# A change to a kernel

A Trainium2 kernel in Tile. Each change is traced through the code before it is run; then its result is given, and at the end why.

## The inputs

From the reference program:

~~~python
D_MODEL = 1024
BATCH = 1
SEQ = 256
DEPTH = 2
HEAD_DIM = 64
A_HEADS = 6
B_HEADS = 5
C_HEADS = 5
MIX_WIDTH = (A_HEADS + B_HEADS + C_HEADS) * HEAD_DIM
DILATED_PATTERNS = ((128, 1), (512, 4), (2048, 16))
MLA_Q_RANK = 256
MLA_KV_RANK = 128
MLA_NOPE_DIM = 64
MLA_ROPE_DIM = 32
MLA_V_DIM = HEAD_DIM
IDX_HEADS = 8
IDX_DIM = 64
IDX_ROPE_DIM = 32
TOPK_MAX = 256
D_FF = 2816
MACARON_WEIGHT = 0.5
N_BUCKETS = 32
MAX_DISTANCE = 128
ROPE_THETA = 10000.0
QBLOCK = 128
RMS_EPS = 1e-6
N_MOD = 9
NEG_INF = -1e30
IN_SPLITS = (A_HEADS * HEAD_DIM, A_HEADS * HEAD_DIM, A_HEADS * HEAD_DIM,
             MLA_Q_RANK, MLA_KV_RANK, MLA_ROPE_DIM,
             C_HEADS * HEAD_DIM, C_HEADS * HEAD_DIM, C_HEADS * HEAD_DIM,
             IDX_HEADS * IDX_DIM, IDX_DIM, IDX_HEADS)
IN_WIDTH = sum(IN_SPLITS)
kernel_name = 'hybrid_dilated_mla_dsa_macaron_adaln'
~~~

The reference program's inputs, by name, type and shape:

~~~text
x: float32 [1, 256, 1024]
c: float32 [1, 1024]
positions: int32 [1, 256]
rel_bias: float32 [32, 11]
ada_w: float32 [2, 1024, 9216]
ada_b: float32 [2, 9216]
norm_ffn1: float32 [2, 1024]
ffn1_w_gu: float32 [2, 1024, 5632]
ffn1_w_down: float32 [2, 2816, 1024]
norm_mix: float32 [2, 1024]
w_in: float32 [2, 1024, 3112]
mla_q_norm: float32 [2, 256]
mla_w_uq: float32 [2, 256, 480]
mla_kv_norm: float32 [2, 128]
mla_w_ukv: float32 [2, 128, 640]
idx_k_norm: float32 [2, 64]
w_out: float32 [2, 1024, 1024]
norm_ffn2: float32 [2, 1024]
ffn2_w_gu: float32 [2, 1024, 5632]
ffn2_w_down: float32 [2, 2816, 1024]
final_norm: float32 [1024]
~~~

## The kernel

This version passes the check below. Parts that the changes do not touch are left out, as marked.

~~~python
from contextlib import ExitStack
import numpy as np
import concourse.bass as bass
import concourse.tile as tile
from concourse import mybir
from concourse._compat import with_exitstack
from concourse.masks import make_identity
F32 = mybir.dt.float32
F32R = mybir.dt.float32r
I32 = mybir.dt.int32
AF = mybir.ActivationFunctionType
ALU = mybir.AluOpType
PSUM = bass.MemoryType.PSUM
DRAM = bass.MemoryType.DRAM
P = 128
DEPTH = 2
D = 1024
KD = D // P
T = 256
NT = T // P
DFF = 2816
NB = DFF // 256
# ... lines 23 to 28 stand in the diff
QA, KA, VA, CQ, CKV, KR, QC, KC, VC, IQ, IK, IW = (
    0, 384, 768, 1152, 1408, 1536, 1568, 1888, 2208, 2528, 3040, 3104)
# ... lines 31 to 36 stand in the diff
            0.0010000000474974513, 0.000562341301701963, 0.0003162277571391314, 0.00017782794020604342]
BUCKET_FIRST = [0, 1, 2, 3, 4, 5, 6, 7, 8, 9, 10, 11, 12, 13, 14, 15,
                16, 19, 21, 24, 27, 31, 35, 40, 46, 52, 59, 67, 77, 87, 99, 113]
def ada_unit(l, v, i):
    return ("kc", "ada_w", l, (2 * i, 2 * i + 2), [(v * D, D)])
def gu_unit(name, l, b, side):
    if b == 0:
        return ("kc", name, l, (4 * side, 4 * side + 4), [(0, 256), (DFF, 256)])
    return ("ck", name, l, (0, KD), [(side * DFF + b * 256, 256)])
def dn_unit(name, l, b):
    return ("kc", name, l, (2 * b, 2 * b + 2), [(0, D)])
def win_unit(l, kind, ks, segs):
# ... lines 49 to 69 stand in the diff
    w = w[ks[0] * P:ks[1] * P]
    w = np.concatenate([w[:, c:c + n] for c, n in segs], axis=1)
    nk = ks[1] - ks[0]
    if kind == "kc":
        return w.reshape(nk, P, -1).transpose(1, 0, 2).reshape(P, -1)
    return w.reshape(nk, P, -1, P).transpose(1, 2, 0, 3).reshape(P, -1)
def g1_units(l):
    segs = [(CQ, 384), (IK, 64), (KR, 32), (IW, 8)]
    return [win_unit(l, "kc", (0, 4), segs), win_unit(l, "kc", (4, 8), segs)]
def g2_units(l):
# ... lines 80 to 88 left out
class Stream:
    def __init__(self):
        self.units = []
    def add(self, u):
# ... lines 93 to 95 left out
@with_exitstack
def trunk(ctx, tc, stream, x, cols, rows, positions, rel_bias, ada_b, final_norm, onehot, addc, inv, out, order):
    nc = tc.nc
    V, S, G, PE, SY = nc.vector, nc.scalar, nc.gpsimd, nc.tensor, nc.sync
    cst = ctx.enter_context(tc.tile_pool(name="cst", bufs=1))
    wk = ctx.enter_context(tc.tile_pool(name="wk", bufs=2))
    ps = ctx.enter_context(tc.tile_pool(name="ps", bufs=4, space=PSUM))
    dr = ctx.enter_context(tc.tile_pool(name="dr", bufs=1, space=DRAM))
    off = [0]
    cnt = [0]
# ... lines 106 to 128 stand in the diff
        return ps.tile([P, 512], F32, tag="A", name=nm("pa"))
    def mm3(o, a, b, asl, bsl, first, last):
        ah, al = a
        bh, bl = b
        PE.matmul(o, ah[asl], bh[bsl], start=first, stop=False)
        PE.matmul(o, ah[asl], bl[bsl], start=False, stop=False)
        PE.matmul(o, al[asl], bh[bsl], start=False, stop=last)
# ... lines 136 to 144 stand in the diff
    invt = cst.tile([P, 16], F32, name="invt")
    SY.dma_start(invt, bass.AP(tensor=inv.tensor, offset=inv.offset, ap=[[0, P], [1, 16]]))
    ident = cst.tile([P, P], F32, name="ident")
# ... lines 148 to 155 stand in the diff
    V.memset(mhalf, -0.5)
    invn = cst.tile([P, 3], F32, name="invn")
    for i, w in enumerate((256, 128, 64)):
        V.memset(invn[:, i:i + 1], 1.0 / w)
    cond = cst.tile([P, KD], F32, name="cond")
    S.activation(cond, colt[:, 0:8], AF.Silu)
    def rsqrt(dst, src):
        G.tensor_tensor(dst, src, mhalf[:, :src.shape[1]], op=ALU.pow)
    cosf = cst.tile([P, NT, 32], F32, name="cosf")
    sinf = cst.tile([P, NT, 32], F32, name="sinf")
    def rope_tables():
        pos = cst.tile([P, NT], F32, name="pos")
        V.tensor_copy(pos, pos_i)
        a = cst.tile([P, NT, 16], F32, name="rt_a")
        k = cst.tile([P, NT, 16], F32, name="rt_k")
        kh = cst.tile([P, NT, 16], F32, name="rt_kh")
        kl = cst.tile([P, NT, 16], F32, name="rt_kl")
        for t in range(NT):
            V.tensor_scalar(a[:, t], invt, pos[:, t:t + 1], None, op0=ALU.mult)
        magic = 1.5 * 2.0 ** 23
        two_pi = 2.0 * np.pi
        def bits(v, n):
            e = np.floor(np.log2(abs(v)))
            q = 2.0 ** (e - n + 1)
            return float(np.round(v / q) * q)
        c1 = bits(two_pi, 11)
        c2 = bits(two_pi - c1, 11)
        c3 = float(np.float32(two_pi - c1 - c2))
        V.tensor_scalar(k, a, 1.0 / two_pi, None, op0=ALU.mult)
        V.tensor_scalar(k, k, magic, None, op0=ALU.add)
        V.tensor_scalar(k, k, -magic, None, op0=ALU.add)
        V.tensor_scalar(kh, k, 1.0 / 4096.0, None, op0=ALU.mult)
        V.tensor_scalar(kh, kh, magic, None, op0=ALU.add)
        V.tensor_scalar(kh, kh, -magic, None, op0=ALU.add)
        V.tensor_scalar(kh, kh, 4096.0, None, op0=ALU.mult)
        V.tensor_sub(kl, k, kh)
        for m, c in ((kh, c1), (kl, c1), (kh, c2), (kl, c2), (k, c3)):
            V.scalar_tensor_tensor(a, m, -c, a, op0=ALU.mult, op1=ALU.add)
        lim = 3.1415925
        V.tensor_scalar(a, a, lim, -lim, op0=ALU.min, op1=ALU.max)
        V.tensor_scalar(k, a, -1.0, None, op0=ALU.mult)
        V.tensor_tensor(kl, a, k, op=ALU.max)
        V.tensor_scalar(kl, kl, -1.0, float(np.pi / 2), op0=ALU.mult, op1=ALU.add)
        S.activation(sinf[:, :, 16:32], a, AF.Sin)
# ... lines 200 to 230 stand in the diff
                PE.matmul(p, flip, s[:, j * 512:(j + 1) * 512], start=True, stop=True)
                V.tensor_copy(biasm[:, 4 * q + 2 * j:4 * q + 2 * j + 2, :], p.rearrange("p (h j) -> p h j", h=2))
    class Ada:
        def __init__(self, l, v):
            self.l, self.v, self.i = l, v, 0
# ... lines 236 to 249 stand in the diff
        def finish(self):
            l, v, acc = self.l, self.v, self.acc
            if v in (G1, G2, G3):
                hi, lo = split(acc)
                g = wk.tile([P, D], F32, tag="gate", name=nm("gate"), bufs=1)
                for j in range(2):
                    p = psB()
                    js = slice(j * 512, (j + 1) * 512)
                    PE.matmul(p, ones_r, hi[:, js], start=True, stop=False)
                    PE.matmul(p, ones_r, lo[:, js], start=False, stop=True)
                    S.activation(g[:, js], p, AF.Copy, scale=(1.0 if v == G2 else 0.5))
                mods[l, v] = g
# ... lines 262 to 275 stand in the diff
        def __init__(self, jobs, parts):
            self.q = [Ada(*j) for j in jobs]
            self.n = 4 * len(jobs)
            self.parts, self.i = parts, 0
        def run(self):
            for _ in range(spread(self.n, self.parts, self.i)):
                self.q[0].step()
                if self.q[0].i == 4:
                    self.q.pop(0)
            self.i += 1
    def rstd_of(t, z):
        ss = wk.tile([P, 4], F32, tag="ss", name=nm("ss"), bufs=4)
        for j in range(2):
            js = slice(j * 512, (j + 1) * 512)
            S.activation(z[:, js], h[t][:, js], AF.Square, scale=1.0 / 32.0, accum_out=ss[:, j:j + 1])
# ... lines 291 to 297 stand in the diff
        for j in range(2):
            js = slice(j * 512, (j + 1) * 512)
            if j == 0:
                V.tensor_scalar(z[:, js], h[t][:, js], r, None, op0=ALU.mult)
            else:
                S.activation(z[:, js], h[t][:, js], AF.Copy, scale=r)
            p = psB()
# ... lines 305 to 315 stand in the diff
                    S.activation(o, pp[j][:, c * P:(c + 1) * P], AF.Identity, bias=sh[:, k:k + 1], scale=a[:, k:k + 1])
            zz = z[:, j * 512:(j + 1) * 512].rearrange("p (c t) -> p c t", c=4)
# ... lines 318 to 345 stand in the diff
    def ffn(l, wgu, wdn, nT, norm_fns, jobs, gate_v, first=False):
        acc = [[None, None], [None, None]]
        skew = 2
        gu_units_, dn_units_, act = {}, {}, {}
        def get_gu(b):
            if b not in gu_units_:
                gg = split_unit(load(gu_unit(wgu, l, b, 0)), 2048)
                uu = split_unit(load(gu_unit(wgu, l, b, 1)), 2048)
                gu_units_[b] = (gg, uu)
            return gu_units_[b]
        def gu_mm(p, f):
            gg, uu = get_gu(f // 2)
            for w, o in ((gg[f % 2], 0), (uu[f % 2], 256)):
                for k in range(KD):
                    mm3(p[:, o:o + T], w, (nT[0][:, k], nT[1][:, k]), (slice(None), slice(k * P, (k + 1) * P)),
                        slice(None), k == 0, k == KD - 1)
        def gu_rows(t):
            p = psB()
            ws = [w for side in get_gu(0) for w in side]
            for k in range(KD):
                a = [n[:, k, t * P:(t + 1) * P] for n in nT]
                cs = slice((k % 2) * 512, (k % 2 + 1) * 512)
                mm3(p, a, ws[k // 2], slice(None), (slice(None), cs), k == 0, k == KD - 1)
            sil = wk.tile([P, T], F32, tag="sil", name=nm("sil"))
            S.activation(sil, p[:, 0:256], AF.Silu)
            pr = wk.tile([P, T], F32, tag="pr", name=nm("pr"))
            V.tensor_tensor(pr, sil, p[:, 256:512], op=ALU.mult)
            return pr
        def gu_act(p, f):
            sil = wk.tile([P, T], F32, tag="sil", name=nm("sil"))
            S.activation(sil, p[:, 0:256], AF.Silu)
            pr = wk.tile([P, T], F32, tag="pr", name=nm("pr"))
            V.tensor_tensor(pr, sil, p[:, 256:512], op=ALU.mult)
            ch = chunk_tile()
# ... lines 380 to 388 stand in the diff
        for f in range(2):
            p = psB()
            for t in range(NT):
                PE.transpose(p[:, t * P:(t + 1) * P], pr[t][:, f * P:(f + 1) * P], ident)
            act[f] = chunk_tile()
            S.copy(act[f][0], p[:, 0:T])
            V.tensor_sub(act[f][1], p[:, 0:T], act[f][0].bitcast(F32))
        for b in range(NB):
            get_gu(b)
            for f in (2 * b, 2 * b + 1):
# ... lines 399 to 420 stand in the diff
        t1 = ta[:, 0:32 * g].rearrange("p (g d) -> p g d", g=g)
        t2 = tb[:, 0:32 * g].rearrange("p (g d) -> p g d", g=g)
        V.tensor_tensor(t1, xv, cosf[:, t, None, :].to_broadcast([P, g, 32]), op=ALU.mult)
        V.tensor_tensor(t2[:, :, 0:16], xv[:, :, 16:32], sinf[:, t, None, 0:16].to_broadcast([P, g, 16]), op=ALU.mult)
        V.tensor_tensor(t2[:, :, 16:32], xv[:, :, 0:16], sinf[:, t, None, 16:32].to_broadcast([P, g, 16]), op=ALU.mult)
        V.tensor_add(xv, t1, t2)
    def mixer(l, nT, norm_fns, jobs):
        sl = slice(None)
        gains = wk.tile([P, 448], F32, tag="gains", name=nm("gains"), bufs=1)
        SY.dma_start(gains, bass.AP(tensor=rows.tensor, offset=rows.offset + l * 448, ap=[[0, P], [1, 448]]))
        def tok_proj(p, t, ws, w0, width):
            k = 0
            nk = sum(n for _, n in ws)
            for w, n in ws:
                for i in range(n):
                    a = (nT[0][:, k, t * P:(t + 1) * P], nT[1][:, k, t * P:(t + 1) * P])
                    wv = w0(i)
                    PE.matmul(p, a[0], w[0][:, wv], start=(k == 0), stop=False)
                    PE.matmul(p, a[0], w[1][:, wv], start=False, stop=False)
                    PE.matmul(p, a[1], w[0][:, wv], start=False, stop=(k == nk - 1))
                    k += 1
        def kc_split(units):
            ws = []
            for u in units:
                n = unit_len(u)
                nk = u[3][1] - u[3][0]
                for w in split_unit(load(u), n):
                    ws.append((w, nk // 2))
            return ws, n // nk
        def tok_full(t, units_ws, width):
            p = psA()
            tok_proj(p[:, 0:width], t, units_ws, lambda i: slice(i * width, (i + 1) * width), width)
# ... lines 453 to 458 left out
        for t in range(NT):
            p = tok_full(t, w1, wd1)
            st = wk.tile([P, 12], F32, tag="st", name=nm("st"), bufs=2)
            cc = wk.tile([P, 488], F32, tag="cc", name=nm("cc"), bufs=2)
            for i, (a, b) in enumerate(((0, 256), (256, 384), (384, 448))):
                S.activation(cc[:, a:b], p[:, a:b], AF.Square, accum_out=st[:, i:i + 1])
            V.tensor_tensor(st[:, 3:6], st[:, 0:3], invn, op=ALU.mult)
            V.tensor_scalar(st[:, 6:9], st[:, 3:6], EPS, None, op0=ALU.add)
            rsqrt(st[:, 9:12], st[:, 6:9])
            for i, (a, b) in enumerate(((0, 256), (256, 384), (384, 448))):
                V.scalar_tensor_tensor(cc[:, a:b], p[:, a:b], st[:, 9 + i:10 + i], gains[:, a:b],
                                       op0=ALU.mult, op1=ALU.mult)
            S.copy(cc[:, 448:480], p[:, 448:480])
# ... lines 472 to 478 stand in the diff
        tok = []
        for t in range(NT):
            tk = wk.tile([P, D], F32, tag="tok", name=nm("iqq"))
            p = tok_full(t, w2, wd2)
# ... lines 483 to 491 stand in the diff
            for i in range(3):
                PE.transpose(p[:, i * P:(i + 1) * P], cqk[t][:, i * P:(i + 1) * P], ident)
# ... lines 494 to 500 stand in the diff
                PE.transpose(p[:, i * P:(i + 1) * P], tok[t][:, i * P:(i + 1) * P], ident)
            S.copy(iqT[:, :, t * P:(t + 1) * P], p.rearrange("p (c t) -> p c t", c=4))
        work = wk.tile([P, 384], F32, tag="work", name=nm("work"), bufs=1)
        msk = wk.tile([P, 384], F32R, tag="msk", name=nm("msk"), bufs=1)
        causal = biasm[:, nbias - 1, :]
        for hh in range(IDXH):
            hs = slice((hh % 2) * 64, (hh % 2) * 64 + 64)
# ... lines 508 to 514 stand in the diff
                V.scalar_tensor_tensor(work[:, a:b], rel[:, a:b], cqk[t][:, 480 + hh:481 + hh],
                                       other if hh == 0 else work[:, a:b], op0=ALU.mult, op1=ALU.add)
        m8 = wk.tile([P, 2, 8], F32, tag="m8", name=nm("m8"), bufs=1)
        for r in range(TOPK // 8):
            for t, (a, b) in enumerate(((0, 128), (128, 384))):
# ... lines 520 to 540 stand in the diff
        def wchunk(p, w, c0):
            for k in range(KD):
# ... lines 543 to 549 stand in the diff
            cw += split_unit(load(u), 2048)
        qkC = qk_tiles()
        for i in range(5):
            p = psA()
            wchunk(p, cw[i], 0)
            if i < 2:
                S.activation(qkC[i], p[:, 0:256], AF.Copy, scale=0.125)
                continue
            for half in range(2):
                src = p[half * 64:half * 64 + 64, 0:256]
                s = 2 * i + half
                if s < CH:
                    S.activation(qkC[s // 2][(s % 2) * 64:(s % 2) * 64 + 64, :], src, AF.Copy, scale=0.125)
                else:
# ... lines 564 to 570 stand in the diff
            tok_proj(p[:, 128:320], t, cv, lambda i: slice(i * 192, (i + 1) * 192), 192)
            S.copy(vC[:, t, 0:320], p[:, 0:320])
        otok = []
        def head(qT, kT, v, hv, bias, use_mask, hout):
            p = psB()
            PE.matmul(p[:, 0:128], qT[:, 0:128], kT[:, 0:128], start=True, stop=not use_mask)
            if use_mask:
                PE.matmul(p[:, 0:128], identr, msk[:, 0:128], start=False, stop=True)
            PE.matmul(p[:, 128:384], qT[:, 128:256], kT[:, 0:256], start=True, stop=not use_mask)
            if use_mask:
                PE.matmul(p[:, 128:384], identr, msk[:, 128:384], start=False, stop=True)
            neg = wk.tile([P, 384], F32, tag="neg", name=nm("neg"), bufs=2)
            sm = wk.tile([P, 6], F32, tag="sm", name=nm("sm"), bufs=4)
            for t, (a, b) in enumerate(((0, 128), (128, 384))):
                V.tensor_tensor_reduce(out=neg[:, a:b], in0=p[:, a:b], in1=bias[:, 128:256] if t == 0 else bias,
                                       op0=ALU.add, op1=ALU.min, scale=-1.0, scalar=3.0e38, accum_out=sm[:, t:t + 1])
            pe = wk.tile([P, 384], F32, tag="pe", name=nm("pe"), bufs=2)
            for t, (a, b) in enumerate(((0, 128), (128, 384))):
                S.activation(pe[:, a:b], neg[:, a:b], AF.Exp, bias=sm[:, t:t + 1], scale=-1.0,
                             accum_out=sm[:, 2 + t:3 + t])
            V.reciprocal(sm[:, 4:6], sm[:, 2:4])
            pt = psB()
            for i in range(3):
                PE.transpose(pt[:, i * P:(i + 1) * P], pe[:, i * P:(i + 1) * P], ident)
            pT = wk.tile([P, 384], F32, tag="pT", name=nm("pT"), bufs=2)
# ... lines 596 to 599 left out
            hv = slice(hv * HD, (hv + 1) * HD)
            PE.matmul(p[:, 384:448], pT[:, 0:128], v[:, 0, hv], start=True, stop=True)
            PE.matmul(p[:, 448:512], pT[:, 128:256], v[:, 0, hv], start=True, stop=False)
            PE.matmul(p[:, 448:512], pT[:, 256:384], v[:, 1, hv], start=False, stop=True)
            if not otok:
                for t in range(NT):
                    otok.append(wk.tile([P, D], F32, tag="tok", name=nm("otok")))
            for t in range(NT):
                V.tensor_scalar(otok[t][:, hout * HD:(hout + 1) * HD], p[:, 384 + t * HD:448 + t * HD],
                                sm[:, 4 + t:5 + t], None, op0=ALU.mult)
        qkB = []
        for hh in range(BH):
            p = psB()
# ... lines 613 to 625 stand in the diff
            S.activation(qkA[j], p[:, 0:256], AF.Copy, scale=0.125)
            V.tensor_copy(qkA[3 + j], p[:, 256:512])
        def headB(i):
            head(qkB[i][:, 0:256], qkB[i][:, 256:512], vB, i, causal, False, AH + i)
        def headC(i):
            hs = slice((i % 2) * 64, (i % 2) * 64 + 64)
            head(qkC[i // 2][hs, :], qkC[3 + i // 2][hs, :], vC, i, biasm[:, AH + i, :], True, AH + BH + i)
        def headA(i):
            hs = slice((i % 2) * 64, (i % 2) * 64 + 64)
            head(qkA[i // 2][hs, :], qkA[3 + i // 2][hs, :], vA, i, biasm[:, i, :], False, i)
        a_chunk(0)
        headB(0)
        headB(1)
        a_chunk(1)
        headB(2)
        headB(3)
# ... lines 642 to 650 stand in the diff
        for i in range(1, CH):
            headC(i)
        acc = [[psA() for _ in range(2)] for _ in range(NT)]
        seq = [c for pr in WO_ORDER for c in pr]
        oT, wo = {}, {}
        def prep(ci):
# ... lines 657 to 663 stand in the diff
            chn = chunk_tile()
# ... lines 665 to 697 stand in the diff
        r = rstd_of(t, z)
        for j in range(2):
            js = slice(j * 512, (j + 1) * 512)
            V.scalar_tensor_tensor(z[:, js], h[t][:, js], r, fn[:, js], op0=ALU.mult, op1=ALU.mult)
            SY.dma_start(out[t * P:(t + 1) * P, js], z[:, js])
def shape_tables():
    i = np.arange(512)
    d = 255 - i
    bucket = np.searchsorted(np.asarray(BUCKET_FIRST), np.maximum(d, 0), side="right") - 1
    onehot = ((bucket[None, :] == np.arange(32)[:, None]) & (d >= 0)[None, :]).astype(np.float32)
    cnt = (d >= 0) * ((d <= 128).astype(int) + (d % 4 == 0) + (d % 16 == 0))
    la = np.where(cnt > 0, np.log(np.maximum(cnt, 1)), NEG).astype(np.float32)
    lc = np.where(d >= 0, 0.0, NEG).astype(np.float32)
    return onehot, np.stack([la] * AH + [lc] * (CH + 1))
def build(order, arrays, out_shape):
    import concourse.bacc as bacc
    nc = bacc.Bacc("TRN2", target_bir_lowering=False, num_devices=1)
# ... lines 715 to 721 stand in the diff
_STREAM_LEN = DEPTH * (D * 9 * D + 2 * (D * 2 * DFF + DFF * D) + D * IN_W + D * D + 256 * 480 + 128 * 640)
def kernel(**inputs):
    from concourse.bass_utils import run_bass_kernel_spmd
    inp = {n: np.asarray(a) for n, a in inputs.items()}
# ... lines 726 to 732 stand in the diff
        "positions": inp["positions"].reshape(NT, P).T, "rel_bias": inp["rel_bias"], "ada_b": inp["ada_b"],
        "final_norm": inp["final_norm"], "onehot": onehot, "addc": addc,
        "inv": np.asarray(ROPE_INV, np.float32),
    }
    specs = {n: (a.shape, a.dtype) for n, a in arrays.items()}
    specs["stream"] = ((_STREAM_LEN,), np.float32)
    order = []
    nc = build(order, specs, (T, D))
    stream = np.empty(_STREAM_LEN, np.float32)
    o = 0
    for u in order:
        d = unit_data(u, inp)
# ... lines 745 to 748 left out
    feeds = {f"in_{n}_dram": np.ascontiguousarray(a) for n, a in arrays.items()}
    r = run_bass_kernel_spmd(nc, [feeds], core_ids=[0])
    return r.results[0]["out_0_dram"].reshape(1, T, D)
~~~

## The check

Each version is built for the chip and then run in the instruction-level simulator with its race detector on. The run must end, and the outputs must be finite and agree with the reference within bounds. A version can fail by a data race, a semaphore race, a deadlock, NaN or inf, wrong values, a read of memory that it has not written, or a refusal by the build. The simulator fills memory that was never written with NaN and refuses most reads of bytes that still belong to an earlier tile. Tile gives a tile its slot at its first write; tiles of one tag take their slots in the order in which the code first writes them, while other ready work may be reordered; a deadlock over slots is found when the kernel is built.

## Change 1, to the kernel above

~~~diff
--- before.py
+++ after.py
@@ -23,6 +23,7 @@
 HD = 64
 AH, BH, CH = 6, 5, 5
 EPS = 1e-6
+HP = 400
 NEG = -1e30
 TOPK = T // 4
 IDXH = 8
@@ -31,6 +32,8 @@
 IN_W = 3112
 G1W = 488
 SH1, SC1, G1, SH2, SC2, G2, SH3, SC3, G3 = range(9)
+MOD_COLS = (SH1, SC1, SH2, SC2, SH3, SC3)
+NCOLS = 8 + DEPTH * 24 + DEPTH * len(MOD_COLS) * KD
 ROPE_INV = [1.0, 0.5623413324356079, 0.3162277638912201, 0.17782793939113617,
             0.10000000149011612, 0.05623413249850273, 0.03162277489900589, 0.017782794311642647,
             0.009999999776482582, 0.005623413249850273, 0.003162277629598975, 0.0017782794311642647,
@@ -49,21 +52,21 @@
     return (kind, "w_in", l, ks, segs)
 def wo_unit(l, c0, c1):
     return ("rows", "w_out", l, (c0, c1), [(0, D)])
-def up_unit(l):
-    return ("up", "mla", l, None, None)
+def up_unit(l, part):
+    return ("up", part, l, None, None)
 def unit_len(u):
     kind, name, l, ks, segs = u
     if kind == "up":
-        return 2 * 480 + 640
+        return 2 * 480 if name == "uq" else 640
     if kind == "rows":
         return 2 * D
     return (ks[1] - ks[0]) * sum(n for _, n in segs)
 def unit_data(u, inp):
     kind, name, l, ks, segs = u
+    if kind == "up" and name == "uq":
+        return inp["mla_w_uq"][l].reshape(2, P, 480).transpose(1, 0, 2).reshape(P, -1)
     if kind == "up":
-        uq = inp["mla_w_uq"][l].reshape(2, P, 480).transpose(1, 0, 2).reshape(P, -1)
-        ukv = inp["mla_w_ukv"][l].reshape(P, BH, 2, HD).transpose(0, 2, 1, 3).reshape(P, -1)
-        return np.concatenate([uq, ukv], axis=1)
+        return inp["mla_w_ukv"][l].reshape(P, BH, 2, HD).transpose(0, 2, 1, 3).reshape(P, -1)
     w = inp[name][l]
     if kind == "rows":
         return np.concatenate([w[c * P:(c + 1) * P] for c in ks], axis=1)
@@ -106,23 +109,31 @@
     def nm(s):
         cnt[0] += 1
         return f"{s}_{cnt[0]}"
-    def load(u):
+    def load(u, tag="raw"):
         n = unit_len(u)
-        t = wk.tile([P, 2048], F32, tag="raw", name=nm("raw"), bufs=3)
+        if tag == "raw":
+            t = wk.tile([P, 2048], F32, tag="raw", name=nm("raw"), bufs=3)
+        else:
+            t = x4(nm("up"))
         SY.dma_start(t[:, :n], stream[off[0]:off[0] + P * n].rearrange("(p n) -> p n", p=P))
         off[0] += P * n
         order.append(u)
         return t
-    def split(src):
+    def x4(name, dt=F32):
+        return wk.tile([P, D], dt, tag="x4", name=name, bufs=9)
+    def split(src, big=False):
         n = src.shape[1]
-        hi = wk.tile([P, 1024], F32R, tag="hi", name=nm("hi"), bufs=6)
-        lo = wk.tile([P, 1024], F32R, tag="lo", name=nm("lo"), bufs=6)
+        if big:
+            hi, lo = x4(nm("xhi"), F32R), x4(nm("xlo"), F32R)
+        else:
+            hi = wk.tile([P, 1024], F32R, tag="hi", name=nm("hi"), bufs=6)
+            lo = wk.tile([P, 1024], F32R, tag="lo", name=nm("lo"), bufs=6)
         S.copy(hi[:, :n], src)
         V.tensor_sub(lo[:, :n], src, hi[:, :n].bitcast(F32))
         return hi, lo
-    def split_unit(t, n):
+    def split_unit(t, n, big=False):
         h = n // 2
-        return [split(t[:, 0:h]), split(t[:, h:n])]
+        return [split(t[:, 0:h], big), split(t[:, h:n], big)]
     def psB():
         return ps.tile([P, 512], F32, tag="B", name=nm("pb"))
     def psA():
@@ -136,9 +147,8 @@
     h = []
     for t in range(NT):
         ht = cst.tile([P, D], F32, name=f"h{t}")
-        SY.dma_start(ht, x[t * P:(t + 1) * P, :])
         h.append(ht)
-    colt = cst.tile([P, 56], F32, name="colt")
+    colt = cst.tile([P, NCOLS], F32, name="colt")
     SY.dma_start(colt, cols)
     pos_i = cst.tile([P, NT], I32, name="pos_i")
     SY.dma_start(pos_i, positions)
@@ -148,8 +158,10 @@
     make_identity(nc, ident)
     identr = cst.tile([P, P], F32R, name="identr")
     V.tensor_copy(identr, ident)
-    ones_f = cst.tile([P, P], F32, name="ones_f")
+    ones_f = wk.tile([P, T], F32, tag="sil", name="ones_f")[:, 0:P]
     V.memset(ones_f, 1.0)
+    ones_c = cst.tile([P, 1], F32, name="ones_c")
+    V.memset(ones_c, 1.0)
     ones_r = cst.tile([P, P], F32R, name="ones_r")
     V.tensor_copy(ones_r, ones_f)
     mhalf = cst.tile([P, 4], F32, name="mhalf")
@@ -200,31 +212,30 @@
         S.activation(cosf[:, :, 0:16], kl, AF.Sin)
         V.tensor_copy(cosf[:, :, 16:32], cosf[:, :, 0:16])
         V.tensor_scalar(sinf[:, :, 0:16], sinf[:, :, 16:32], -1.0, None, op0=ALU.mult)
-    rope_tables()
     nbias = AH + CH + 1
     biasm = cst.tile([P, nbias, T], F32, name="biasm")
     def bias_tables():
         rb = cst.tile([32, nbias], F32, name="rb")
         V.memset(rb, 0.0)
-        SY.dma_start(rb[:, 0:AH + CH], rel_bias)
-        oh = wk.tile([P, D], F32, tag="acc", name="oh")
-        SY.dma_start(oh[0:32, 0:512], onehot)
-        SY.dma_start(oh[32:32 + nbias, 512:1024], addc)
+        G.dma_start(rb[:, 0:AH + CH], rel_bias)
+        oh = wk.tile([P, D], F32, tag="tok", name="oh")
+        G.dma_start(oh[0:32, 0:512], onehot)
+        G.dma_start(oh[32:32 + nbias, 512:1024], addc)
         p = psB()
         PE.matmul(p[0:nbias, :], rb, oh[0:32, 0:512], start=True, stop=True)
-        g = wk.tile([P, D], F32, tag="acc", name="gtab")
-        SY.dma_start(g[0:nbias, 512:1024], addc)
+        g = wk.tile([P, D], F32, tag="tok", name="gtab")
+        G.dma_start(g[0:nbias, 512:1024], addc)
         V.tensor_add(g[0:nbias, 0:512], p[0:nbias, :], g[0:nbias, 512:1024])
         scr = dr.tile([nbias, 512], F32, name="scr")
-        SY.dma_start(scr, g[0:nbias, 0:512])
+        G.dma_start(scr, g[0:nbias, 0:512])
         flip = wk.tile([P, T], F32, tag="sil", name="flip")[:, 0:P]
         G.memset(flip, 0.0)
         G.affine_select(out=flip, in_=flip, compare_op=ALU.not_equal, fill=1.0, base=-(P - 1),
                         pattern=[[1, P]], channel_multiplier=1)
         src = scr[:, :]
         for q in range(nbias // 4):
-            s = wk.tile([P, D], F32, tag="acc", name=nm("brev"))
-            SY.dma_start(s.rearrange("p (h j) -> p h j", h=4),
+            s = wk.tile([P, D], F32, tag="tok", name=nm("brev"))
+            G.dma_start(s.rearrange("p (h j) -> p h j", h=4),
                          bass.AP(tensor=src.tensor, offset=src.offset + q * 4 * 512, ap=[[1, P], [512, 4], [1, T]]))
             for j in range(2):
                 p = psB()
@@ -236,14 +247,20 @@
             self.acc = None
         def step(self):
             l, v, i = self.l, self.v, self.i
+            gate = v in (G1, G2, G3)
             if i == 0:
-                self.acc = wk.tile([P, D], F32, tag="acc", name=nm("acc"))
-                G.memset(self.acc, 0.0)
-                SY.dma_start(self.acc[0:1, :], ada_b[l:l + 1, v * D:(v + 1) * D])
+                self.acc = x4(nm("acc"))
+                if gate:
+                    G.memset(self.acc, 0.0)
+                    G.dma_start(self.acc[0:1, :], ada_b[l:l + 1, v * D:(v + 1) * D])
             raw = load(ada_unit(l, v, i))
             for kk in range(2):
-                V.scalar_tensor_tensor(self.acc, raw[:, kk * D:(kk + 1) * D], cond[:, 2 * i + kk:2 * i + kk + 1],
-                                       self.acc, op0=ALU.mult, op1=ALU.add)
+                k = 2 * i + kk
+                src = raw[:, kk * D:(kk + 1) * D]
+                if k == 0 and not gate:
+                    V.tensor_scalar(self.acc, src, cond[:, 0:1], None, op0=ALU.mult)
+                else:
+                    V.scalar_tensor_tensor(self.acc, src, cond[:, k:k + 1], self.acc, op0=ALU.mult, op1=ALU.add)
             self.i += 1
             if self.i == 4:
                 self.finish()
@@ -262,14 +279,15 @@
                 return
             p = psB()
             for k in range(KD):
-                PE.matmul(p[:, k:k + 1], acc[:, k * P:(k + 1) * P], ones_f[:, 0:1], start=True, stop=True)
-            m = wk.tile([P, KD], F32, tag="modc", name=nm("modc"), bufs=4)
+                PE.matmul(p[:, k:k + 1], acc[:, k * P:(k + 1) * P], ones_c, start=True, stop=True)
+            m = wk.tile([P, KD], F32, tag="modc", name=nm("modc"), bufs=8)
+            b = MOD_COLS.index(v)
+            b0 = 8 + DEPTH * 24 + (l * len(MOD_COLS) + b) * KD
+            V.tensor_add(m, p[:, 0:KD], colt[:, b0:b0 + KD])
             if v in (SC1, SC2, SC3):
                 s = {SC1: 0, SC2: 1, SC3: 2}[v]
                 gc = colt[:, 8 + 24 * l + 8 * s:16 + 24 * l + 8 * s]
-                V.scalar_tensor_tensor(m, p[:, 0:KD], 1.0, gc, op0=ALU.add, op1=ALU.mult)
-            else:
-                V.tensor_copy(m, p[:, 0:KD])
+                V.scalar_tensor_tensor(m, m, 1.0, gc, op0=ALU.add, op1=ALU.mult)
             mods[l, v] = m
     mods = {}
     class Jobs:
@@ -291,7 +309,7 @@
         V.scalar_tensor_tensor(ss[:, 2:3], ss[:, 0:1], EPS, ss[:, 1:2], op0=ALU.add, op1=ALU.add)
         rsqrt(ss[:, 3:4], ss[:, 2:3])
         return ss[:, 3:4]
-    def norm_tile(t, nT, a, sh):
+    def norm_a(t):
         z = wk.tile([P, D], F32, tag="tok", name=nm("z"))
         r = rstd_of(t, z)
         pp = []
@@ -305,11 +323,13 @@
             for c in range(4):
                 PE.transpose(p[:, c * P:(c + 1) * P], z[:, j * 512 + c * P:j * 512 + (c + 1) * P], ident)
             pp.append(p)
+        return z, pp
+    def norm_b(t, nT, z, pp, a, sh):
         for j in range(2):
             for c in range(4):
                 k = 4 * j + c
                 o = z[:, k * P:(k + 1) * P]
-                if c % 2 == 0:
+                if j == 0:
                     V.tensor_scalar(o, pp[j][:, c * P:(c + 1) * P], a[:, k:k + 1], sh[:, k:k + 1],
                                     op0=ALU.mult, op1=ALU.add)
                 else:
@@ -318,28 +338,25 @@
             hs = nT[0][:, 4 * j:4 * j + 4, t * P:(t + 1) * P]
             S.copy(hs, zz)
             V.tensor_sub(nT[1][:, 4 * j:4 * j + 4, t * P:(t + 1) * P], zz, hs.bitcast(F32))
-    def norm(l, vsc, vsh):
+    def norm(l, vsc, vsh, early=None):
         nT = [wk.tile([P, KD, T], F32R, tag=f"nT{i}", name=nm("nT"), bufs=1) for i in range(2)]
-        return nT, [lambda t=t: norm_tile(t, nT, mods[l, vsc], mods[l, vsh]) for t in range(NT)]
-    def residual(t, acc, g):
-        z = wk.tile([P, D], F32, tag="tok", name=nm("rz"))
-        for j in range(2):
-            js = slice(j * 512, (j + 1) * 512)
-            V.tensor_tensor(z[:, js], acc[t][j], g[:, js], op=ALU.mult)
-            V.tensor_add(h[t][:, js], h[t][:, js], z[:, js])
-    def rowacc(acc, t, a, w, first, last):
-        ah, al = a
-        wh, wl = w
+        def one(t):
+            with tc.high_priority(offset=HP):
+                z, pp = norm_a(t) if early is None else early[t]
+                norm_b(t, nT, z, pp, mods[l, vsc], mods[l, vsh])
+        return nT, [lambda t=t: one(t) for t in range(NT)]
+    def residual(t, j, acc, g):
+        z = wk.tile([P, T * 2], F32, tag="rz", name=nm("rz"))
+        js = slice(j * 512, (j + 1) * 512)
+        with tc.high_priority(offset=HP):
+            V.tensor_tensor(z, acc[t][j], g[:, js], op=ALU.mult)
+            V.tensor_add(h[t][:, js], h[t][:, js], z)
+    def rowacc(acc, t, js_, a, w, first, last):
         ts_ = slice(t * P, (t + 1) * P)
-        for j in range(2):
-            js = slice(j * 512, (j + 1) * 512)
-            PE.matmul(acc[t][j], ah[:, ts_], wh[:, js], start=first, stop=False)
-        for j in range(2):
-            js = slice(j * 512, (j + 1) * 512)
-            PE.matmul(acc[t][j], ah[:, ts_], wl[:, js], start=False, stop=False)
-        for j in range(2):
-            js = slice(j * 512, (j + 1) * 512)
-            PE.matmul(acc[t][j], al[:, ts_], wh[:, js], start=False, stop=last)
+        for x, y in ((0, 0), (0, 1), (1, 0)):
+            for j in js_:
+                PE.matmul(acc[t][j], a[x][:, ts_], w[y][:, j * 512:(j + 1) * 512],
+                          start=first and x + y == 0, stop=last and x == 1)
     def chunk_tile():
         return (wk.tile([P, T], F32R, tag="chh", name=nm("chh"), bufs=6),
                 wk.tile([P, T], F32R, tag="chl", name=nm("chl"), bufs=6))
@@ -380,9 +397,8 @@
             S.copy(ch[0], pr)
             V.tensor_sub(ch[1], pr, ch[0].bitcast(F32))
             act[f] = ch
-        def down(f, ts_):
-            for t in ts_:
-                rowacc(acc, t, act[f], dn_units_[f // 2][f % 2], f == 0, f == 2 * NB - 1)
+        def down(f, t, js_):
+            rowacc(acc, t, js_, act[f], dn_units_[f // 2][f % 2], f == 0, f == 2 * NB - 1)
         for t in range(NT):
             norm_fns[t]()
         pr = [gu_rows(t) for t in range(NT)]
@@ -399,22 +415,26 @@
                 if b:
                     p = psB()
                     gu_mm(p, f)
-                    gu_act(p, f)
-            dn_units_[b] = split_unit(load(dn_unit(wdn, l, b)), 2048)
+                    with tc.high_priority(offset=HP):
+                        gu_act(p, f)
+            dn_units_[b] = split_unit(load(dn_unit(wdn, l, b)), 2048, b >= NB - skew)
             jobs.run()
-            if b == 3 and first:
+            if b == 6 and first:
                 bias_tables()
+                rope_tables()
             if b == 1:
                 for t in range(NT):
                     for j in range(2):
                         acc[t][j] = psA()
-            if 1 <= b <= NB - skew:
-                for f in (2 * b - 2, 2 * b - 1):
-                    down(f, range(NT))
-        for t in range(NT):
-            for f in range(2 * (NB - skew), 2 * NB):
-                down(f, [t])
-            residual(t, acc, mods[l, gate_v])
+            for bd in ([NB - skew - 1] if b == NB - 1 else [b - 1] if 1 <= b < NB - skew else []):
+                for f in (2 * bd, 2 * bd + 1):
+                    for t in range(NT):
+                        down(f, t, range(2))
+        for t in range(NT):
+            for j in range(2):
+                for f in range(2 * (NB - skew), 2 * NB):
+                    down(f, t, [j])
+                residual(t, j, acc, mods[l, gate_v])
     def rope_inplace(xv, t, g):
         ta = wk.tile([P, T], F32, tag="sil", name=nm("ta"))
         tb = wk.tile([P, T], F32, tag="pr", name=nm("tb"))
@@ -472,7 +492,7 @@
             S.activation(cc[:, 480:488], p[:, 480:488], AF.Copy, scale=float(IDXH ** -0.5 * HD ** -0.5))
             rope_inplace(bass.AP(tensor=cc.tensor, offset=cc[:, 384:385].offset, ap=[cc[:, 384:385].ap[0], [64, 2], [1, 32]]), t, 2)
             cqk.append(cc)
-            rep = wk.tile([P, 2, HD], F32, tag="rep", name=nm("rep"), bufs=2)
+            rep = wk.tile([P, T], F32, tag="sil", name=nm("rep"))[:, 0:P].rearrange("p (a b) -> p a b", a=2)
             V.tensor_copy(rep, cc[:, None, 384:448].to_broadcast([P, 2, HD]))
             ikr.append(rep)
         w2, wd2 = kc_split(g2_units(l))
@@ -483,9 +503,11 @@
             S.copy(tk[:, 0:512], p)
             rope_inplace(tk[:, 0:512].rearrange("p (g d) -> p g d", g=8)[:, :, 0:32], t, 8)
             tok.append(tk)
-        up = load(up_unit(l))
-        cT = wk.tile([P, 3, T], F32, tag="cT", name=nm("cT"), bufs=1)
-        ikT = wk.tile([P, T], F32, tag="ikT", name=nm("ikT"), bufs=1)
+        uq = load(up_unit(l, "uq"), "acc")
+        ukv = load(up_unit(l, "ukv"), "acc")
+        c4 = x4(nm("cT"))
+        cT = c4[:, 0:768].rearrange("p (c t) -> p c t", c=3)
+        ikT = c4[:, 768:1024]
         for t in range(NT):
             ts_ = slice(t * P, (t + 1) * P)
             p = psB()
@@ -494,7 +516,7 @@
             PE.transpose(p[:, 384:512], ikr[t].rearrange("p a b -> p (a b)"), ident)
             S.copy(cT[:, :, ts_], p[:, 0:384].rearrange("p (c t) -> p c t", c=3))
             V.tensor_copy(ikT[:, ts_], p[:, 384:512])
-        iqT = wk.tile([P, 4, T], F32, tag="iqT", name=nm("iqT"), bufs=1)
+        iqT = x4(nm("iqT")).rearrange("p (c t) -> p c t", c=4)
         for t in range(NT):
             p = psB()
             for i in range(4):
@@ -508,7 +530,7 @@
             p = psB()
             PE.matmul(p[:, 0:128], iqT[hs, hh // 2, 0:128], ikT[hs, 0:128], start=True, stop=True)
             PE.matmul(p[:, 128:384], iqT[hs, hh // 2, 128:256], ikT[hs, 0:256], start=True, stop=True)
-            rel = wk.tile([P, 384], F32, tag="rel", name=nm("rel"), bufs=2)
+            rel = wk.tile([P, 384], F32, tag="neg", name=nm("rel"), bufs=2)
             S.activation(rel, p[:, 0:384], AF.Relu)
             for t, (a, b) in enumerate(((0, 128), (128, 384))):
                 other = causal[:, 128:256] if t == 0 else causal
@@ -520,21 +542,21 @@
                 V.max(m8[:, t], work[:, a:b])
                 V.match_replace(work[:, a:b], m8[:, t], work[:, a:b], -3.4e38)
         V.tensor_scalar(msk, work, -3.2e38, -(2.0 ** 100), op0=ALU.is_gt, op1=ALU.mult)
-        ktok, vB = [], wk.tile([P, NT, 384], F32, tag="v", name=nm("vB"), bufs=2)
+        ktok, vB = [], x4(nm("vB"))[:, 0:768].rearrange("p (t c) -> p t c", t=NT)
         for t in range(NT):
             ts_ = slice(t * P, (t + 1) * P)
             p = psA()
             for i in range(2):
-                PE.matmul(p[:, 0:480], cT[:, i, ts_], up[:, i * 480:(i + 1) * 480], start=(i == 0), stop=(i == 1))
+                PE.matmul(p[:, 0:480], cT[:, i, ts_], uq[:, i * 480:(i + 1) * 480], start=(i == 0), stop=(i == 1))
             S.activation(tok[t][:, 512:992], p[:, 0:480], AF.Copy, scale=float(96 ** -0.5))
             rope_inplace(tok[t][:, 512:992].rearrange("p (g d) -> p g d", g=BH)[:, :, 64:96], t, BH)
             kt = wk.tile([P, 480], F32, tag="ktok", name=nm("ktok"), bufs=2)
             ktv = kt.rearrange("p (g d) -> p g d", g=BH)
             p = psA()
-            PE.matmul(p[:, 0:320], cT[:, 2, ts_], up[:, 960:1280], start=True, stop=True)
+            PE.matmul(p[:, 0:320], cT[:, 2, ts_], ukv[:, 0:320], start=True, stop=True)
             S.copy(ktv[:, :, 0:64], p[:, 0:320].rearrange("p (g d) -> p g d", g=BH))
             p = psA()
-            PE.matmul(p[:, 0:320], cT[:, 2, ts_], up[:, 1280:1600], start=True, stop=True)
+            PE.matmul(p[:, 0:320], cT[:, 2, ts_], ukv[:, 320:640], start=True, stop=True)
             S.copy(vB[:, t, 0:320], p[:, 0:320])
             V.tensor_copy(ktv[:, :, 64:96], cqk[t][:, None, 448:480].to_broadcast([P, BH, 32]))
             ktok.append(kt)
@@ -543,7 +565,7 @@
                 mm3(p[:, c0:c0 + 256], w, (nT[0][:, k], nT[1][:, k]), (sl, slice(k * P, (k + 1) * P)), sl,
                     k == 0, k == KD - 1)
         def qk_tiles():
-            return [wk.tile([P, T], F32, tag="qk", name=nm("qk"), bufs=10) for _ in range(6)]
+            return [c for n in ("q", "k") for x in [x4(nm(n))] for c in (x[:, 0:256], x[:, 256:512], x[:, 512:768])]
         cu = c_units(l)
         cw = []
         for u in cu[:3]:
@@ -564,7 +586,7 @@
                     j = s - CH
                     V.tensor_copy(qkC[3 + j // 2][(j % 2) * 64:(j % 2) * 64 + 64, :], src)
         cv = [(w, 4) for w in split_unit(load(cu[3]), 8 * 192)]
-        vC = wk.tile([P, NT, 384], F32, tag="v", name=nm("vC"), bufs=2)
+        vC = x4(nm("vC"))[:, 0:768].rearrange("p (t c) -> p t c", t=NT)
         for t in range(NT):
             p = psA()
             tok_proj(p[:, 0:128], t, [(cw[5], 8)], lambda i: slice(i * 128, (i + 1) * 128), 128)
@@ -613,13 +635,15 @@
             for t in range(NT):
                 PE.transpose(p[0:96, t * P:(t + 1) * P], tok[t][:, 512 + hh * 96:512 + (hh + 1) * 96], ident)
                 PE.transpose(p[0:96, 256 + t * P:256 + (t + 1) * P], ktok[t][:, hh * 96:(hh + 1) * 96], ident)
-            qk = wk.tile([96, 512], F32, tag="qkB", name=nm("qkB"), bufs=5)
+            qk = wk.tile([96, 512], F32, tag="qkB", name=nm("qkB"), bufs=3)
             S.copy(qk, p[0:96, :])
             qkB.append(qk)
         au = a_units(l)
         qkA = qk_tiles()
         def a_chunk(j):
             w = split_unit(load(au[j]), 2048)
+            if j < 2:
+                jobs.run()
             p = psA()
             wchunk(p, w[0], 0)
             wchunk(p, w[1], 256)
@@ -642,9 +666,8 @@
         a_chunk(2)
         headB(4)
         headC(0)
-        jobs.run()
         av, wda = kc_split(av_units(l))
-        vA = wk.tile([P, NT, 384], F32, tag="v", name=nm("vA"), bufs=2)
+        vA = x4(nm("vA"))[:, 0:768].rearrange("p (t c) -> p t c", t=NT)
         for t in range(NT):
             p = tok_full(t, av, wda)
             S.copy(vA[:, t, :], p[:, 0:384])
@@ -657,7 +680,7 @@
             c = seq[ci]
             if ci % 2 == 0:
                 u = wo_unit(l, *WO_ORDER[ci // 2])
-                wo[ci], wo[ci + 1] = split_unit(load(u), 2048)
+                wo[ci], wo[ci + 1] = split_unit(load(u), 2048, ci == 6)
             p = psB()
             for t in range(NT):
                 PE.transpose(p[:, t * P:(t + 1) * P], otok[t][:, c * P:(c + 1) * P], ident)
@@ -665,33 +688,39 @@
             S.copy(chn[0], p[:, 0:256])
             V.tensor_sub(chn[1], p[:, 0:256], chn[0].bitcast(F32))
             oT[ci] = chn
-        def wout(ci, tt):
-            for t in tt:
-                rowacc(acc, t, oT[ci], wo[ci], ci == 0, ci == 7)
+        def wout(ci, t, js_):
+            rowacc(acc, t, js_, oT[ci], wo[ci], ci == 0, ci == 7)
         for ci in range(5):
             headA(ci)
             prep(ci)
-            wout(ci, range(NT))
+            for t in range(NT):
+                wout(ci, t, range(2))
         headA(5)
         for ci in range(5, 8):
             prep(ci)
-        wout(5, range(NT))
-        for t in range(NT):
-            for ci in (6, 7):
-                wout(ci, [t])
-            residual(t, acc, mods[l, G2])
-    start = Jobs([(0, SC1), (0, SH1)], 1)
+        for t in range(NT):
+            for j in range(2):
+                for ci in (5, 6, 7):
+                    wout(ci, t, [j])
+                residual(t, j, acc, mods[l, G2])
+    start = Jobs([(0, SC1), (0, SH1)], 2)
     start.run()
+    for t in range(NT):
+        SY.dma_start(h[t], x[t * P:(t + 1) * P, :])
+    early = [norm_a(t) for t in range(NT)]
+    start.run()
+    plan = {(0, 1): [(0, G1), (0, SC2), (0, SH2), (0, SC3)], (0, 2): [(0, SH3), (0, G2)],
+            (0, 3): [(0, G3), (1, SC1), (1, SH1), (1, SC2), (1, SH2)],
+            (1, 1): [(1, G1), (1, SC3), (1, SH3)], (1, 2): [(1, G2)], (1, 3): [(1, G3)]}
     for l in range(DEPTH):
-        nT, fns = norm(l, SC1, SH1)
-        ffn(l, "ffn1_w_gu", "ffn1_w_down", nT, fns,
-            Jobs([(l, G1), (l, SC2), (l, SH2), (l, SC3), (l, SH3)], NB), G1, l == 0)
+        nT, fns = norm(l, SC1, SH1, early)
+        early = None
+        ffn(l, "ffn1_w_gu", "ffn1_w_down", nT, fns, Jobs(plan[l, 1], NB), G1, l == 0)
         nT, fns = norm(l, SC2, SH2)
-        mixer(l, nT, fns, Jobs([(l, G2)], 1))
+        mixer(l, nT, fns, Jobs(plan[l, 2], 2))
         nT, fns = norm(l, SC3, SH3)
-        nxt = [(l + 1, SC1), (l + 1, SH1)] if l + 1 < DEPTH else []
-        ffn(l, "ffn2_w_gu", "ffn2_w_down", nT, fns, Jobs([(l, G3)] + nxt, NB), G3)
-    fn = wk.tile([P, D], F32, tag="acc", name="fn")
+        ffn(l, "ffn2_w_gu", "ffn2_w_down", nT, fns, Jobs(plan[l, 3], NB), G3)
+    fn = x4("fn")
     SY.dma_start(fn, bass.AP(tensor=final_norm.tensor, offset=final_norm.offset, ap=[[0, P], [1, D]]))
     for t in range(NT):
         z = wk.tile([P, D], F32, tag="tok", name=nm("fz"))
@@ -715,7 +744,7 @@
     aps = {n: nc.dram_tensor(f"in_{n}_dram", s, mybir.dt.from_np(np.dtype(t)), kind="ExternalInput").ap()
            for n, (s, t) in arrays.items()}
     o = nc.dram_tensor("out_0_dram", out_shape, F32, kind="ExternalOutput").ap()
-    with tile.TileContext(nc) as tc:
+    with tile.TileContext(nc, schedule_with_timeline_sim=True) as tc:
         trunk(tc, aps["stream"], aps["x"], aps["cols"], aps["rows"], aps["positions"], aps["rel_bias"],
               aps["ada_b"], aps["final_norm"], aps["onehot"], aps["addc"], aps["inv"], o, order)
     return nc
@@ -726,7 +755,8 @@
     onehot, addc = shape_tables()
     cols = np.concatenate(
         [inp["c"].reshape(KD, P).T]
-        + [inp[n][l].reshape(KD, P).T for l in range(DEPTH) for n in ("norm_ffn1", "norm_mix", "norm_ffn2")], axis=1)
+        + [inp[n][l].reshape(KD, P).T for l in range(DEPTH) for n in ("norm_ffn1", "norm_mix", "norm_ffn2")]
+        + [inp["ada_b"][l, v * D:(v + 1) * D].reshape(KD, P).T for l in range(DEPTH) for v in MOD_COLS], axis=1)
     rows = np.concatenate([inp["mla_q_norm"], inp["mla_kv_norm"], inp["idx_k_norm"]], axis=1)
     arrays = {
         "x": inp["x"].reshape(T, D), "cols": cols, "rows": rows,
~~~

### Trace

1. The hunks, in diff order:
 - Constants: `HP`, `MOD_COLS`, `NCOLS` = 8+48+96 = 152.
 - `up` unit split into `uq` (960 columns) and `ukv` (640).
 - `load`, `x4`, `split`: new tag `x4`, 9 slots of 4 KiB.
 - `colt` widened; `h` loads moved; `ones_f` put on tag `sil`, `ones_c` new.
 - Bias tables: DMAs on `G`, tag `tok`; rope and bias tables run at `b == 6`.
 - `Ada`: `acc` on `x4`, bias from `colt`, `modc` 4 to 8 slots.
 - `norm_tile` cut into `norm_a` and `norm_b`; residual on tag `rz`; `rowacc` takes columns.
 - `ffn`: last two down units on `x4`, later down schedule.
 - Mixer: `rep` on `sil`; `cT`, `ikT`, `iqT`, V and QK on `x4`; `rel` on `neg`; `qkB` 5 to 3.
 - Driver: `start` in two parts, `early` norms between, a `plan` of jobs.
 - Builder flag, and extra columns in `cols`.

2. Stream data. `uq` is 2 x 480 = 960 columns and `ukv` 640, together the old 1600, so `_STREAM_LEN` holds. `up[:, 960:1280]` becomes `ukv[:, 0:320]` and `up[:, 1280:1600]` becomes `ukv[:, 320:640]`: the same columns. The host appends 12 blocks of 8 columns to the 56, giving 152, and `b0 = 56 + (l*6 + b)*8` follows the same order.

3. SBUF space. Removed bytes per partition: `acc` 8192, `rep` 1024, `cT` 3072, `ikT` 1024, `iqT` 4096, `rel` 3072, `v` 6144, `qk` 10240, two `qkB` 4096, `ones_f` 512, in all 41472. Added: `x4` 36864, `rz` 4096, `colt` 384, `modc` 128, `ones_c` 4 (32 if padded), in all 41476 to 41504. Growth is at most 32 bytes. A sum of the visible tags comes to about 212384 bytes, and the Trainium skill's SBUF page gives about 208 KiB usable (212992). It fits, narrowly.

4. `rep` on `sil`, 2 slots. First writes run `ta`, `rep0`, `ta`, `rep1`, then `ta` for the first `iqq` rope. At that point both slots are held by `rep0` and `rep1`. Does `ta` wait on something behind itself? `rep0` is freed by `PE.transpose(p[:, 384:512], ikr[t]...)`, which needs `ident` and a B bank, and nothing from `tok`. It can run while the rope waits, so there is no cycle.

5. `x4` in `ffn`. Units 9 and 10 take 4 tiles each, 8 in all, and a running `acc` is the ninth. A new `acc` needs the previous one released, and `finish` reads it without taking another `x4` tile. Activation chunks: unit 8 is now consumed at b = 10, so chunks 16 to 21 are live together, six against `bufs=6`. The trips give bd = 0..7 for b = 1..8, none at b = 9, 8 at b = 10, and f = 18..21 at the end: every f once. This holds.

6. `plan`. SC2, SH2, SC3 and SH3 of layer 0 are made before the norms that use them, as are layer 1's six. `gate` has one slot, and each new gate job runs in the phase after the residual that read the previous gate. `modc`: the ninth tile needs SC1 of layer 0, long read. This holds.

7. Driver start. `start = Jobs([(0, SC1), (0, SH1)], 2)` has n = 8 steps and two parts. The body of `spread` is left out; it spreads 8 over 2 parts, so 4 and 4 is the plain reading. The shape of the code agrees: two `start.run()` calls stand with `early` between them. The first run finishes SC1, the second SH1.

8. B banks through that start. `ps` has `bufs=4`, and each `[P, 512]` F32 tile is one 2 KiB bank. Tags A and B with four slots each take all 8 banks that the Trainium skill's PSUM page gives a partition, so B has exactly 4.
 - SC1 `finish`: `p = psB()`, read by `V.tensor_add(m, p[:, 0:KD], ...)`, then released.
 - `norm_a(0)`: two tiles, one per j, written by the transposes and kept by `pp.append(p)`.
 - `norm_a(1)`: two more. All four B slots now belong to `pp` tiles.
 - SH1 `finish`: `p = psB()`, first written by `PE.matmul(p[:, k:k + 1], acc[:, k * P:(k + 1) * P], ones_c, ...)`. It needs a fifth slot.

9. What frees a `pp` tile? Its remaining readers are in `norm_b`: `V.tensor_scalar(o, pp[j][...], a[:, k:k + 1], sh[:, k:k + 1], ...)` for j = 0, and `S.activation(o, pp[j][...], AF.Identity, bias=sh[:, k:k + 1], ...)` for j = 1. Both take `sh`, which is `mods[l, SH1]`. Every reader of every `pp` bank in `norm_b` needs it.

10. What writes `sh`? `m = wk.tile(... tag="modc" ...)` is filled by `V.tensor_add(m, p[:, 0:KD], colt[...])` from SH1's own `p`. So SH1's `p` waits for a `pp` slot, the `pp` slot for `norm_b`, `norm_b` for `m`, and `m` for SH1's `p`. That is a cycle over slots of tag B.

11. Can reordering break it? SH1's `p` could take a B slot only ahead of some `pp` tile. Tiles of one tag are first written in code order, however, and the four `pp` tiles come before it in the code. `tc.high_priority` is entered only around `norm_b` and does not move that order. The old code ran both jobs to the end before any norm and consumed each pair of banks inside `norm_tile`, so it had no such wait. Only an uneven `spread` that gave all eight steps to the first run would avoid it, against its name and against the purpose of the second call.

12. Remaining places. With three `qkB` slots, the transposes for hh = 3 and 4 can park in two B banks while `headB(0)` uses the other two. They have read `tok` by then, so `otok` gets its slots. In `bias_tables`, `flip` holds one `sil` slot while `gu_act` uses the other. The moved `h` loads precede `norm_a`. The bias DMAs on `G` move plain F32 between DRAM and SBUF, legal for that queue. `ones_c` is F32 SBUF and is set before use.

13. Weighing. Space, stream offsets, job plan and the other tags close. The one fault is the B-bank cycle at the very start: five B tiles are needed at once where four exist, and the fifth produces what would release the others. It does not depend on the schedule. No illegal operand is visible that would stop the build sooner. The forecast is a slot deadlock, found while the kernel is built.

Verdict before the run: it deadlocks (chance of passing: 4 in 100).

### Result

The version deadlocked.

~~~text
DeadlockException: Deadlock detected!
Tile gains_1336_7859 (needed by I-7860, InstDMACopy from kernel.py::450) is waiting for a slot of tag 'gains' of pool 'wk' (bufs=1); all of that tag's slots are held by gains_353_2232.
Tile oh_1382 (needed by I-1383, InstDMACopy from kernel.py::222) is waiting for a slot of tag 'tok' of pool 'wk' (bufs=2); all of that tag's slots are held by z_12_147, z_8_129.
Tile pb_21_182 (needed by I-183, InstMatmult from kernel.py::282) is waiting for a slot of tag 'B' of pool 'ps' (bufs=4); all of that tag's slots are held by pb_10_136, pb_11_142, pb_14_154, pb_15_160.
Tile hi_55_330 (needed by I-332, InstTensorCopy from kernel.py::131) is waiting for a slot of tag 'hi' of pool 'wk' (bufs=6); all of that tag's slots are held by hi_27_222, hi_29_226, hi_32_232, hi_34_236, hi_48_313, hi_50_317.
Tile raw_79_472 (needed by I-473, InstDMACopy from kernel.py::118) is waiting for a slot of tag 'raw' of pool 'wk' (bufs=3); all of that tag's slots are held by raw_54_328, raw_59_338, raw_74_462.
If the tiles on a line above must be live at the same time, raise bufs= for their tag or give some of them another tag.
  line 770, in kernel: nc = build(order, specs, (T, D))
  line 747, in build: with tile.TileContext(nc, schedule_with_timeline_sim=True) as tc:
~~~

## Trying a fix

Steps 8 to 11 found it. `pb_21_182` is the bank of SH1's `finish`; `pb_10_136`, `pb_11_142`, `pb_14_154` and `pb_15_160` are the four early `pp` tiles that fill tag B (`bufs=4`). The `oh_1382` line shows their `z_8_129` and `z_12_147` still held.

~~~diff
--- before.py
+++ after.py
@@ -310,5 +310,5 @@
         rsqrt(ss[:, 3:4], ss[:, 2:3])
         return ss[:, 3:4]
-    def norm_a(t):
+    def norm_a(t, bank=psB):
         z = wk.tile([P, D], F32, tag="tok", name=nm("z"))
         r = rstd_of(t, z)
@@ -320,5 +320,5 @@
             else:
                 S.activation(z[:, js], h[t][:, js], AF.Copy, scale=r)
-            p = psB()
+            p = bank()
             for c in range(4):
                 PE.transpose(p[:, c * P:(c + 1) * P], z[:, j * 512 + c * P:j * 512 + (c + 1) * P], ident)
@@ -708,5 +708,5 @@
     for t in range(NT):
         SY.dma_start(h[t], x[t * P:(t + 1) * P, :])
-    early = [norm_a(t) for t in range(NT)]
+    early = [norm_a(t, psA) for t in range(NT)]
     start.run()
     plan = {(0, 1): [(0, G1), (0, SC2), (0, SH2), (0, SC3)], (0, 2): [(0, SH3), (0, G2)],
~~~

The four early tiles take tag A, whose four slots are idle until the `acc` tiles at `b == 1`. SH1's `finish` then finds a B slot, writes `m`, and `norm_b` frees the A slots before the first down matmul. Later norms keep B. No bank is added. What remains is the narrow SBUF total and a second wait in the mixer, where `sil`, `x4` and `qkB` are shared; a count of those closes. Chance of passing: 85 in 100.

The patched version passed the check.

The run confirms that with the early tiles on tag `A` the version builds and passes; the patched version was not run on a chip. The patch cures the slot cycle and adds no wait between SH1 and the early `norm_a` calls, so that overlap stays open. It gives up only tag `A`'s idleness before `acc`. The other norms need no such change: their `norm_a` and `norm_b` run together inside `one`. Steps 4 and 12 argue the reuse of `sil` and `qkB`; the forecast's count of `x4` in the mixer is asserted, not shown. The pass bears out that all three close.

## Why change 1 failed

A tile held until a result exists must not hold a slot that the making of that result still needs. This follows from the four slots of tag `B` and from Tile's rule that tiles of one tag are first written in code order.

Before the change, both jobs ran to their end before any norm, and `norm_tile` wrote and read its own pair of banks with `mods[l, vsh]` already made.

On a chip. The build stops while the instructions are being ordered, so no program exists and nothing reaches a chip.

The trace in hindsight. Steps 8 to 10 decided it. The message names the five tiles; that `sh` comes from the fifth is read from the code. Recounted and right: 41472 bytes removed, 41476 to 41504 added, 152 columns, chunks 16 to 21.

Step 11 has a false phrase: "`tc.high_priority` is entered only around `norm_b`". It also encloses the residual, `gu_act`, and `norm_a(t)` in `one` when `early is None`. Of the `norm_a` calls only the early ones stand outside it. The step's conclusion stays either way, since tiles of one tag are first written in code order.

Step 7 took four and four for the left-out `spread`. The result settles that SH1 finished after the early norms, which is all that the cycle needs. That the space suffices and that the reuse of `sil` and `qkB` closes is settled by the patched version, which keeps both.

To carry over. When a producer is split from its consumer so that other work runs between, count, for each tag in PSUM and in SBUF, the tiles held across the gap plus those the work between needs on the same tag, and check whether the consumer that frees the held tiles needs that work's result.
